# A change to a kernel

A Trainium2 kernel in raw Bass. Each change is traced through the code before it is run; then its result is given, and at the end why.

## The inputs

From the reference program:

~~~python
D_MODEL = 1024
BATCH = 1
SEQ = 512
DEPTH = 2
DEC_BATCH = 8
DEC_SEQ = 8
PAST_LEN = 1024
PAGE_SIZE = 128
N_A_LAYERS = (DEPTH + 1) // 2
N_C_LAYERS = DEPTH // 2
MIX_WIDTH = D_MODEL
S5_WIDTH = MIX_WIDTH // 2
S5_GROUP = 16
S5_GROUPS = S5_WIDTH // S5_GROUP
S5_STATE = 64
S5_DT_MIN = 0.001
S5_DT_MAX = 0.1
MOBA_HEADS = 8
MOBA_HEAD_DIM = (MIX_WIDTH - S5_WIDTH) // MOBA_HEADS
MOBA_BLOCK = 256
MOBA_TOPK = 3
MOBA_QCHUNK = 16
ROPE_THETA = 500000.0
ROPE_DIM = MOBA_HEAD_DIM // 4
HGRN_WIDTH = MIX_WIDTH // 2
HGRN_HEADS = 4
HGRN_HEAD_DIM = HGRN_WIDTH // HGRN_HEADS
HGRN_CHUNK = 64
SB_HEADS = 8
SB_HEAD_DIM = (MIX_WIDTH - HGRN_WIDTH) // SB_HEADS
SB_QBLOCK = 128
IN_A = S5_WIDTH + 3 * MOBA_HEADS * MOBA_HEAD_DIM
IN_C = 4 * HGRN_WIDTH + 3 * SB_HEADS * SB_HEAD_DIM
D_FF = 2816
CONV_W = 3
PLE_DIM = 256
POOL_NUM = 5
POOL_DEN = 4
EPS = 1e-6
NEG = -1e30
kernel_name = 'hybrid_s5_moba_hgrn2_stickbreak_step'
~~~

The reference program's inputs, by name, type and shape:

~~~text
x_prompt: float32 [1, 512, 1024]
x_sample: float32 [8, 8, 1024]
p_prompt: float32 [2, 1, 512, 256]
p_sample: float32 [2, 8, 8, 256]
cache_moba_k: float32 [1, 80, 128, 8, 64]
cache_moba_v: float32 [1, 80, 128, 8, 64]
state_s5_re: float32 [1, 8, 32, 64]
state_s5_im: float32 [1, 8, 32, 64]
state_hgrn: float32 [1, 8, 4, 128, 128]
cache_sb_k: float32 [1, 80, 128, 8, 64]
cache_sb_v: float32 [1, 80, 128, 8, 64]
state_ffn: float32 [2, 8, 2, 5632]
page_table: int32 [8, 8]
g_mix_pre: float32 [2, 1024]
g_mix_post: float32 [2, 1024]
g_ffn_pre: float32 [2, 1024]
g_ffn_post: float32 [2, 1024]
w_ffn_up: float32 [2, 1024, 5632]
w_ffn_conv: float32 [2, 3, 5632]
b_ffn_conv: float32 [2, 5632]
w_ffn_down: float32 [2, 2816, 1024]
w_ple_proj: float32 [2, 256, 1024]
w_ple_gate: float32 [2, 1024, 1024]
g_ple: float32 [2, 1024]
w_in_a: float32 [1, 1024, 2048]
w_out_a: float32 [1, 1024, 1024]
s5_a_re: float32 [1, 32, 64]
s5_a_im: float32 [1, 32, 64]
s5_log_dt: float32 [1, 32]
s5_b_re: float32 [1, 32, 64, 16]
s5_b_im: float32 [1, 32, 64, 16]
s5_c_re: float32 [1, 32, 16, 64]
s5_c_im: float32 [1, 32, 16, 64]
s5_d: float32 [1, 32, 16]
s5_w_glu: float32 [1, 512, 512]
s5_b_glu: float32 [1, 512]
w_in_c: float32 [1, 1024, 3584]
w_out_c: float32 [1, 1024, 1024]
hgrn_lb: float32 [2, 512]
g_hgrn_norm: float32 [1, 128]
~~~

## The kernel

This version passes the check below. Parts that the changes do not touch are left out, as marked.

~~~python
from contextlib import ExitStack
import concourse.bass as bass
import numpy as np
from concourse import mybir
F32 = mybir.dt.float32
F32R = mybir.dt.float32r
I32 = mybir.dt.int32
ALU = mybir.AluOpType
ACT = mybir.ActivationFunctionType
AXX = mybir.AxisListType.X
P = 128
D = 1024
KD = D // P
TP = 512
NB = 8
TS = 8
NS = NB * TS
T = TP + NS
# ... lines 19 to 21 left out
FT = DFF // P
PLE = 256
PAST = 1024
PAGE = 128
NPG = PAST // PAGE
NH = 8
HD = 64
# ... lines 29 to 36 left out
HH = 4
CL = 128
NCL = TP // CL
LEVELS = [64, 32, 16, 8, 4, 2, 1]
EPS = 1e-6
NEG = -1e30
ATT_SCALE = HD ** -0.5
# ... lines 44 to 47 left out
RAW = 4
# ... lines 49 to 59 left out
LCON = [{"cos": 0, "sin": T, "causal": 2 * T, "new": 2 * T + P},
        {"reset": 0, "level": T, "causal": T + 7 * 64, "new": T + 7 * 64 + P}]
NLCON = 2 * T + P + NB // 2 * NS
def build(nc, A):
    with ExitStack() as ctx:
        def sb(name, cols, dt=F32, parts=P):
            return ctx.enter_context(nc.sbuf_tensor("sb_" + name, [parts, cols], dt))
        def sem(name):
            return ctx.enter_context(nc.semaphore(name))
# ... lines 69 to 82 left out
        lcon = sb("lcon", NLCON)
        vec = sb("vec", DEPTH * NVEC)
        small = sb("small", 64)
        rstd = sb("rstd", T)
        pages = sb("pages", NB * NPG, I32, 1)
        arena = sb2("arena", 26300)
        psum = ctx.enter_context(nc.psum_tensor("psum", [P, 8, 512], F32))
        h = h_sb[:, :].rearrange("p (k t) -> p k t", k=KD)
        a = a_sb[:, :].rearrange("p (k t) -> p k t", k=KD)
        y = y_sb[:, :].rearrange("p (k t) -> p k t", k=KD)
# ... lines 93 to 99 stand in the diff
        eps_col = small[:, 0:1]
        one_col = small[:, 1:2]
# ... lines 102 to 105 left out
        def cut(at, n):
            return arena[:, at:at + n]
        def vcol(layer, name, k=0):
            c = layer * NVEC + VEC[name] + k
            return vec[:, c:c + 1]
        pe_stage, act_stage, dve_stage = sem("pe_stage"), sem("act_stage"), sem("dve_stage")
        x_in, con_in, lcon_in, pages_in = (sem(x) for x in ("x_in", "con_in", "lcon_in", "pages_in"))
        slab_in = [sem(f"slab_in{i}") for i in range(RING)]
        acc_ready = sem("acc_ready")
        raw_in = [sem(f"raw_in{i}") for i in range(RAW)]
        draw_in = [sem(f"draw_in{i}") for i in range(DRING)]
        wh_ready, wl_ready, xh_ready, xl_ready, part_done, h_new = (
            sem(x) for x in ("wh_ready", "wl_ready", "xh_ready", "xl_ready", "part_done", "h_new"))
        dve_step, act_step = sem("dve_step"), sem("act_step")
        sq_ready, rs_ready = sem("sq_ready"), sem("rs_ready")
        stored = sem("stored")
# ... lines 122 to 124 left out
            def do(self, ins):
                self.n += 1
                ins.then_inc(self.s, 1)
                self.eng.wait_ge(self.s, self.base + self.n)
# ... lines 129 to 134 left out
        class Engine:
# ... lines 136 to 141 left out
            def fence(self):
                self.eng.drain().then_inc(self.own, 1)
                self.stage += 1
                for s in (pe_stage, act_stage, dve_stage):
                    self.eng.wait_ge(s, self.stage)
        block = ctx.enter_context(nc.Block())
        _c = [0]
        def take(n):
            _c[0] += n
            return _c[0] - n
        zq_at = take(8 * T)
        zqk = cut(zq_at, 8 * T).rearrange("p (m t) -> p m t", m=8)
        vt = cut(take(4 * 512), 4 * 512).rearrange("p (i n) -> p i n", i=4)
        vs = cut(take(512), 512)
# ... lines 156 to 188 left out
        copied = {"act": sem("act_copied"), "dve": sem("dve_copied")}
# ... lines 190 to 197 left out
            def next(self, by="act"):
                s, held = self.n % 4, self.last[self.n % 4]
                self.n += 1
                self.count[by] += 1
                self.last[s] = (copied[by], self.count[by])
                return Tile(s, self.n, self.last[s], held)
# ... lines 204 to 253 left out
        def act_split_rhs(e, src, high, after=None):
# ... lines 255 to 266 left out
        def act_split_slab(e, n, used, off=0):
# ... lines 268 to 302 left out
        def act_norm(e, acc, src, sq, fresh=False):
# ... lines 304 to 316 left out
        def dve_norm(e, acc, src, dst, layer, gain, residual=False, ready=None):
# ... lines 318 to 341 left out
        (dt, adt, mag, mag8, kf, r, r2, sn, cs, nr, den, rden, crr, cii, u0, u1) = tiny[:16]
# ... lines 343 to 536 left out
        def pe_s5_states(e, acc):
# ... lines 538 to 560 left out
            for j in range(4):
                t = acc.next("act")
                wait_emptied(e, t)
                for g2 in range(2):
                    r0 = 64 * g2
# ... lines 566 to 641 left out
        def sp_s5_states(ld):
            ld.sp.wait_ge(mt_zero, 1)
            for j in range(4):
                ld.sp.wait_ge(kp_full, j + 1)
# ... lines 646 to 648 left out
        def pe_s5_out(e, acc):
# ... lines 650 to 653 left out
            for j in range(5):
                if j < 4:
                    t = acc.next("act")
                    wait_emptied(e, t)
                    for g2 in range(2):
                        r0 = 64 * g2
# ... lines 660 to 687 left out
        def act_s5_out(e, acc):
            for what, j, t in s5_out_tiles(acc):
# ... lines 690 to 695 left out
                else:
                    e.eng.activation(y[:, j, :].rearrange("p (c b s) -> p b s c", b=2, s=4),
                                     pair(t.s).rearrange("p b (s c) -> p b s c", s=4),
                                     ACT.Copy).then_inc(copied["act"], 1)
        def pe_glu(e, acc):
            for m in range(4):
# ... lines 702 to 705 left out
                mm_tile(e, pair(t.s), slabs[:, m // 2, 4 * (m % 2):4 * (m % 2) + 4], y, 4).then_inc(acc_ready, 1)
# ... lines 707 to 724 left out
        _c[0] = mixer_free
        kv_at = take(2 * NPG * 512)
        tmp_at = kv_at + 2 * NPG * 512
# ... lines 728 to 742 stand in the diff
                    r0, c, n = 64 * (hh % 2), hh // 2, P * (i + 1)
                    if u >= 2:
                        pe.wait_ge(prob_ready, u - 1)
                    pe.matmul(psum[:, u % 2, 0:n], zqk[r0:r0 + 64, c, i * P:(i + 1) * P], zqk[r0:r0 + 64, 4 + c, 0:n],
                              start=True, stop=True).then_inc(sco_ready, 1)
                if 1 <= u <= len(UNITS):
# ... lines 749 to 752 left out
                    for j in range(i + 1):
                        last = pe.transpose(psum[:, 2 + (u - 1) % 2, j * P:(j + 1) * P],
                                            pb[(u - 1) % 2][:, j * P:(j + 1) * P], ident)
                    last.then_inc(ptr_ready, 1)
                if u >= 2:
# ... lines 758 to 776 stand in the diff
                    n = P * (i + 1)
# ... lines 778 to 780 left out
                    act.activation(pb[u % 2][:, 0:n], psum[:, u % 2, 0:n], ACT.Exp, scale=ATT_SCALE,
                                   bias=stat[:, 2 + u % 2:3 + u % 2], accum_out=stat[:, 4 + u % 2:5 + u % 2])\
                       .then_inc(prob_ready, 1)
                if u >= 1:
# ... lines 785 to 788 left out
                    act.activation(ptb[(u - 1) % 2][:, 0:i + 1, :], psum[:, 2 + (u - 1) % 2, 0:P * (i + 1)]
# ... lines 790 to 798 stand in the diff
                    hh, i = UNITS[u]
# ... lines 800 to 808 left out
                if u >= 1:
                    w = u - 1
                    n = P * (UNITS[w][1] + 1)
                    v.wait_ge(prob_ready, w + 1)
# ... lines 813 to 965 stand in the diff
        ub = [cut(take(TU), TU) for _ in range(4)]
        cb = [cut(take(T), T) for _ in range(4)]
        fst = cut(take(2 * FT * NB * 2), 2 * FT * NB * 2).rearrange("p (m b j) -> p m b j", m=2 * FT, b=NB)
        fo_at = take(2 * FT * 18)
        fo = cut(fo_at, 2 * FT * 18).rearrange("p (m x) -> p m x", m=2 * FT)
        assert _c[0] <= 26300, _c[0]
        ptile = cut(0, 2 * T).rearrange("p (k t) -> p k t", k=2)
        fst_in, pt_in = sem("fst_in"), sem("pt_in")
        conv_a, conv_d, geg_ready, x_new = sem("conv_a"), sem("conv_d"), sem("geg_ready"), sem("x_new")
# ... lines 975 to 990 left out
        def sp_dense(ld, slot0, slabs_n, at, per=1):
# ... lines 992 to 1046 left out
        def act_up(e, acc):
# ... lines 1048 to 1053 left out
            def split_slab(i, n):
                act.wait_ge(raw_in[n % RAW], 16 * (raws[n % RAW] + 1 + n // RAW) + i * (16 * RING // RAW))
# ... lines 1056 to 1129 left out
        def sp_up(ld, n0):
            sp = ld.sp
# ... lines 1132 to 1160 left out
        def act_split_down(e, n, used=None):
# ... lines 1162 to 1278 left out
        _c[0] = mixer_free
        def heads(at, n=T):
# ... lines 1281 to 1284 left out
        s0_at = take(NB * HH * P)
        s0 = cut(s0_at, NB * HH * P).rearrange("p (b h v) -> p b h v", b=NB, h=HH)
        sp_state = cut(take(HH * P), HH * P).rearrange("p (h v) -> p h v", h=HH)
        att_at = take(HH * NCL * P)
# ... lines 1289 to 1361 left out
        def pe_hgrn(e):
# ... lines 1363 to 1371 left out
            for i, w in enumerate(LEVELS):
                pe.wait_ge(qk_ready, i + 1)
                b0 = 5 if i % 2 == 0 else 0
# ... lines 1375 to 1415 left out
            for hh in range(HH):
                b0 = 5 if hh % 2 == 0 else 0
# ... lines 1418 to 1432 left out
        def act_hgrn(e):
# ... lines 1434 to 1454 left out
            e.st.do(act.activation(ex.rearrange("p h (a n) -> p (h a) n", a=2), psum[:, :, 0:HALF], ACT.Ln,
                                   scale=1.0 / P, bias=eps_col))
            act.activation(ex, ex, ACT.Exp, scale=-0.5).then_inc(exa_ready, 1)
        def dve_hgrn(e):
# ... lines 1459 to 1462 left out
            for hh in range(HH):
                do(v.tensor_tensor_scan(out=bh[:, hh, :], data0=lcon[:, L["reset"]:L["reset"] + T], data1=bh[:, hh, :],
                                        initial=0.0, op0=ALU.mult, op1=ALU.add))
# ... lines 1466 to 1471 left out
            def add_level(i):
                w = LEVELS[i]
                b0 = 5 if i % 2 == 0 else 0
# ... lines 1475 to 1487 left out
            for i, w in enumerate(LEVELS):
                cols = T if w <= TS // 2 else TP
                def blocks(z):
# ... lines 1491 to 1494 left out
                tt(xx[:, :, :, 0:w], ref, bb[:, :, :, 0:w], ALU.subtract).then_inc(ex_ready, 1)
# ... lines 1496 to 1519 left out
            for c in range(NCL):
# ... lines 1521 to 1523 left out
                for hh in range(HH):
                    new = psum[:, 5 + c % 2, hh * P:(hh + 1) * P]
# ... lines 1526 to 1533 left out
            for hh in range(HH):
                b0 = 5 if hh % 2 == 0 else 0
                v.wait_ge(sk_mm, hh + 1)
                for b in range(NB):
                    at = TP + (b + 1) * TS - 1
                    last = v.scalar_tensor_tensor(s0[:, b, hh, :], s0[:, b, hh, :], ex[:, hh, at:at + 1],
                                                  psum[:, b0 + b // 4, (b % 4) * P:(b % 4 + 1) * P], ALU.mult, ALU.add)
                last.then_inc(sk_new, 1)
            v.wait_ge(exa_ready, len(LEVELS) + 2)
            g = vec[:, NVEC + VEC["g_hgrn"]:NVEC + VEC["g_hgrn"] + 1]
# ... lines 1544 to 1559 stand in the diff
                    r0, c, n = 64 * (hh % 2), hh // 2, TP - P * j
                    if u >= 2:
                        pe.wait_ge(zc_ready, u - 1)
                    pe.matmul(psum[:, u % 2, 0:n], zqk[r0:r0 + 64, 4 + c, j * P:(j + 1) * P], zqk[r0:r0 + 64, c, j * P:TP],
                              start=True, stop=True).then_inc(zs_ready, 1)
                if 1 <= u <= len(SBU):
# ... lines 1566 to 1572 left out
                    if j < 3:
                        pe.matmul(psum[:, 2 + b, P:n], tri, s_t[b][:, P:n], start=True, stop=False)
                        last = pe.matmul(psum[:, 2 + b, P:n], ones, r_t[b][:, P:n], start=False, stop=True)
                    last.then_inc(tt_ready, 1)
                if u >= 2:
# ... lines 1578 to 1593 stand in the diff
                    act.wait_ge(zs_ready, u + 1)
                    if u >= 2:
                        act.wait_ge(d_ready, u - 1)
                    act.activation(z_t[b][:, 0:n], psum[:, b, 0:n], ACT.Copy, scale=ATT_SCALE).then_inc(zc_ready, 1)
                if 1 <= u <= len(SBU):
# ... lines 1599 to 1601 left out
                    act.activation(e_t[b][:, 0:n], e_t[b][:, 0:n], ACT.Ln, bias=one_col).then_inc(l_ready, 1)
                if u >= 2:
                    n, b = TP - P * SBU[u - 2][1], u % 2
                    act.wait_ge(d_ready, u - 1)
# ... lines 1606 to 1617 stand in the diff
                    n, b = TP - P * SBU[u - 2][1], u % 2
                    v.wait_ge(tt_ready, u - 1)
                    if u >= 4:
                        v.wait_ge(ow_ready, u - 3)
                    tt(w_t[b][:, 0:n], z_t[b][:, 0:n], psum[:, 2 + b, 0:n], ALU.subtract).then_inc(d_ready, 1)
# ... lines 1623 to 1628 left out
                if 1 <= u <= len(SBU):
# ... lines 1630 to 1639 left out
                    if j:
                        r = r_t[1 - b]
# ... lines 1642 to 1681 stand in the diff
            sp.dma_start(h, A["x"].rearrange("(k p) t -> p k t", p=P)).then_inc(x_in, 16)
            sp.dma_start(con[:, :], A["con"]).then_inc(con_in, 16)
            sp.dma_start(vec[:, :], A["vec"]).then_inc(con_in, 16)
            sp.dma_start(small[:, :], A["small"]).then_inc(con_in, 16)
            sp.dma_start(lcon[:, :], A["lcon"][0]).then_inc(lcon_in, 16)
            for dst, name in S5_LOADS:
                sp.dma_start(dst, A[name]).then_inc(s5_in, 16)
# ... lines 1689 to 1696 left out
            sp.dma_start(pages[0:1, :], A["pages"]).then_inc(pages_in, 16)
            sp.wait_ge(pages_in, 16)
            for s in (pe_stage, act_stage, dve_stage):
                sp.wait_ge(s, 4)
# ... lines 1701 to 1713 stand in the diff
            sp.wait_ge(pe_stage, LAST)
            sp.wait_ge(act_stage, LAST)
            sp.wait_ge(dve_stage, LAST)
            stores = 0
            for dst, src in OUT:
                sp.dma_start(dst, src).then_inc(y_stored, 16)
                stores += 16
            sp.wait_ge(y_stored, stores)
        @block.gpsimd
        def _(eng):
            def ended(stage):
                for s in (pe_stage, act_stage, dve_stage):
                    eng.wait_ge(s, stage)
            def store(dst, src):
                eng.dma_start(dst, src).then_inc(stored, 16)
                eng_stores[0] += 16
            eng_stores = [0]
            ended(3)
            store(A["o_mk"], zqk[:, 4:8, :])
            store(A["o_mv"][0:TP].rearrange("(i p) n -> p i n", p=P), vt)
# ... lines 1734 to 1760 stand in the diff
        def _(eng):
            e, acc = Engine(eng, act_stage, act_step), Acc()
# ... lines 1763 to 1771 left out
            act_glu(e, acc)
# ... lines 1773 to 1780 stand in the diff
            act_proj_c(e, acc)
# ... lines 1782 to 1791 stand in the diff
        @block.vector
        def _(eng):
# ... lines 1794 to 1805 left out
            for _ in s5_out_tiles(acc):
                pass
            dve_glu(e, acc)
# ... lines 1809 to 1816 stand in the diff
            dve_proj_c(e, acc)
            e.fence()
# ... lines 1819 to 1828 stand in the diff
        @block.tensor
        def _(eng):
# ... lines 1831 to 1839 left out
            eng.wait_ge(copied["act"], acc.count["act"])
            pe_glu(e, acc)
# ... lines 1842 to 1849 stand in the diff
            e.fence()
# ... lines 1851 to 1858 stand in the diff
def tiles(v):
    return np.asarray(v).reshape(-1, P).T
def shape_constants():
# ... lines 1862 to 1871 left out
    lcon = np.zeros((2, P, NLCON), np.float32)
# ... lines 1873 to 1884 left out
    def new(ok):
# ... lines 1886 to 1904 left out
def lay_out(x):
    A = {}
# ... lines 1907 to 1941 left out
    rows, down = [], []
# ... lines 1943 to 1961 left out
def kernel(**inputs):
# ... lines 1963 to 1966 left out
    A = {n: nc.dram_tensor(n, v.shape, mybir.dt.from_np(v.dtype), kind="ExternalInput").ap() for n, v in arrays.items()}
    for n, shape in OUTS.items():
        A[n] = nc.dram_tensor(n, shape, F32, kind="ExternalOutput").ap()
    build(nc, A)
    r = run_bass_kernel_spmd(nc, [arrays], core_ids=[0]).results[0]
    def keys(v, n):
# ... lines 1973 to 1989 left out
~~~

## The check

Each version is built for the chip and then run in the instruction-level simulator with its race detector on. The run must end, and the outputs must be finite and agree with the reference within bounds. A version can fail by a data race, a semaphore race, a deadlock, NaN or inf, wrong values, a read of memory that it has not written, or a refusal by the build. The simulator fills memory that was never written with NaN and refuses most reads of bytes that still belong to an earlier tile.

## Change 1, to the kernel above

~~~diff
--- before.py
+++ after.py
@@ -93,7 +93,7 @@
         wx = arena[:, 26300 - 4 * SLAB:26300].rearrange("p (s k n) -> p s k n", s=4, k=KD)
         slabs = ring[:, :].rearrange("p (s k n) -> p s k n", s=RING, k=KD)
         dslabs = ring[:, 0:DRING * DSLAB].rearrange("p (s k n) -> p s k n", s=DRING, k=11)
-        split = [(slabs[:, 4 + 2 * i], slabs[:, 5 + 2 * i]) for i in range(2)] + [(wx[:, 2 * i], wx[:, 2 * i + 1]) for i in range(2)]
+        split = [(z[:, at + 2 * i], z[:, at + 1 + 2 * i]) for z, at in ((slabs, RAW), (wx, 0)) for i in range(2)]
         dsplit = [[z[:, at + i * DSLAB:at + (i + 1) * DSLAB].rearrange("p (k n) -> p k n", k=11) for i in range(2)]
                   for z, at in ((ring, DRING * DSLAB), (y_sb, 0))]
         ident, ones, rot, tri = (con[:, CON[x]:CON[x] + P] for x in ("ident", "ones", "rot", "tri"))
@@ -728,15 +728,133 @@
         kv = [z.rearrange("p (g n) -> p g n", g=NPG) for z in (
             cut(kv_at, NPG * 512), cut(kv_at + NPG * 512, NPG * 512),
             ring[:, RAW * SLAB:RING * SLAB], a_sb[:, 0:NPG * 512])]
-        assert _c[0] == tmp_at
-        pb = [cut(tmp_at + i * 512, 512) for i in range(2)]
-        ptb = [cut(tmp_at + (2 + i) * 512, 512).rearrange("p (j n) -> p j n", j=4) for i in range(2)]
+        NPAIR = NB // 2
+        KEYS = PAST + NS
+        _c[0] = tmp_at
+        qz_at = take(4 * NPAIR * 2 * 32)
+        qz_flat = cut(qz_at, 4 * NPAIR * 2 * 32)
+        qz = qz_flat.rearrange("p (c i s x) -> p c i s x", c=4, i=NPAIR, s=2)
+        wz = cut(take(KEYS), KEYS)
+        we = cut(take(KEYS), KEYS)
+        wt = cut(take(9 * P), 9 * P).rearrange("p (g n) -> p g n", g=9)
+        osb = cut(take(2 * P), 2 * P)
+        sst = cut(take(40), 40)
+        unit_at = _c[0]
+        s_new, s_newt, s_out = psum[:, 7, 0:NS], psum[0:NS, 7, NS:NS + P], psum[:, 7, NS + P:NS + 3 * P]
+        def between(pieces, u, last, due):
+            for x in range(u, 8 * NPAIR + 16) if u == last else [u]:
+                for i, p in enumerate(pieces):
+                    for d in due:
+                        if 8 * i + d == x:
+                            next(p, None)
+        kv_in = [sem(f"kv_in{i}") for i in range(4)]
+        queries, k_used, v_used, z_copied, bias_ready, sw_ready, wt_full, wt_ready, rden_ready, o_scaled, ot_full, y_copied = (
+            sem(x) for x in ("queries", "k_used", "v_used", "z_copied", "bias_ready", "sw_ready", "wt_full", "wt_ready",
+                             "rden_ready", "o_scaled", "ot_full", "y_copied"))
+        neg_ready, soft_ready, sub_ready = sem("neg_ready"), sem("soft_ready"), sem("sub_ready")
+        def sp_stream(eng, keys, values, layer):
+            def pair_of(i, n):
+                for s in range(2):
+                    ids = [eng.value_load(pages[0:1, bass.ds((2 * i + s) * NPG + g, 1)], min_val=0,
+                                          max_val=keys.shape[0] - 1) for g in range(NPG)]
+                    for cache, at, used in ((keys, s, k_used), (values, 2 + s, v_used)):
+                        if n is not None:
+                            eng.wait_ge(used, n + s)
+                        for g in range(NPG):
+                            src = cache[bass.ds(ids[g], 1)]
+                            src = src.rearrange("a p n -> p (a n)") if len(cache.shape) == 3 else \
+                                src.rearrange("a p c n -> p (a c n)")
+                            eng.dma_start(kv[at][:, g, :], src).then_inc(kv_in[at], 16)
+            pair_of(0, NB * layer - 1 if layer else None)
+            with eng.Fori(1, NPAIR) as i:
+                pair_of(i, NB * layer - 1 + 2 * i)
+        def pe_sample_pair(e, layer, i):
+            pe = e.eng
+            n = NPAIR * layer + i
+            if i == 0:
+                pe.wait_ge(queries, layer + 1)
+            for s in range(2):
+                pe.wait_ge(kv_in[s], 16 * NPG * (n + 1))
+                keys = kv[s].rearrange("p g (c n) -> p g c n", c=4)
+                for half in range(2):
+                    for c in range(4):
+                        last = pe.matmul(psum[32 * c:32 * c + 32, 5 + half, :], qz[:, c, i, s, :],
+                                         keys[:, 4 * half:4 * half + 4, c, :], start=(s == 0), stop=(s == 1))
+                if s == 1:
+                    if n >= 1:
+                        pe.wait_ge(y_copied, n)
+                    for z in range(2):
+                        for c in range(4):
+                            last = pe.matmul(s_new[32 * c:32 * c + 32], qz[:, c, i, z, :], zqk[:, 4 + c, TP:T],
+                                             start=(z == 0), stop=(z == 1))
+                last.then_inc(k_used, 1)
+                yield
+            pe.wait_ge(sw_ready, n + 1)
+            for g in range(NPG):
+                pe.transpose(psum[:, 5 + g // 4, (g % 4) * P:(g % 4 + 1) * P], wz[:, g * P:(g + 1) * P], ident)
+            pe.transpose(s_newt, wz[:, PAST:KEYS], ident).then_inc(wt_full, 1)
+            yield
+            pe.wait_ge(wt_ready, n + 1)
+            for s in range(2):
+                pe.wait_ge(kv_in[2 + s], 16 * NPG * (n + 1))
+                for g in range(NPG + 1):
+                    rows = P if g < NPG else NS
+                    v = kv[2 + s][:, g, :] if g < NPG else vs
+                    for c in range(4):
+                        last = pe.matmul(s_out[32 * c:32 * c + 32, s * P:(s + 1) * P],
+                                         wt[0:rows, g, 32 * c:32 * c + 32], v[0:rows, c * P:(c + 1) * P],
+                                         start=(g == 0), stop=(g == NPG))
+                last.then_inc(v_used, 1)
+                yield
+            pe.wait_ge(o_scaled, n + 1)
+            for s in range(2):
+                last = pe.transpose(s_out[:, s * P:(s + 1) * P], osb[:, s * P:(s + 1) * P], ident)
+            last.then_inc(ot_full, 1)
+            yield
+        def act_turned(e, n):
+            act = e.eng
+            act.wait_ge(wt_full, n + 1)
+            if n >= 1:
+                act.wait_ge(v_used, 2 * n)
+            act.activation(wt[:, 0:NPG, :].rearrange("p (a g) n -> p a (g n)", a=2), psum[:, 5:7, :], ACT.Copy)
+            act.activation(wt[0:NS, NPG, :], s_newt, ACT.Copy).then_inc(wt_ready, 1)
+        def dve_queries(e):
+            v = e.eng
+            e.st.do(v.memset(qz_flat, 0.0))
+            q = zqk[:, 0:4, TP:T].rearrange("p c (i s t) -> p c i s t", s=2, t=TS)
+            for s in range(2):
+                for g in range(2):
+                    at = 16 * s + 8 * g
+                    e.st.do(v.tensor_copy(qz[64 * g:64 * g + 64, :, :, s, at:at + TS], q[64 * g:64 * g + 64, :, :, s, :]))
+            v.drain().then_inc(queries, 1)
+        def dve_outputs(e, i, n, rden):
+            v = e.eng
+            v.wait_ge(v_used, 2 * n + 2)
+            if n >= 1:
+                v.wait_ge(ot_full, n)
+            if rden is None:
+                v.tensor_copy(osb, s_out).then_inc(o_scaled, 1)
+            else:
+                v.tensor_scalar(osb, s_out, rden, None, ALU.mult).then_inc(o_scaled, 1)
+            yield
+            v.wait_ge(ot_full, n + 1)
+            for s in range(2):
+                for g in range(2):
+                    at = TP + (2 * i + s) * TS
+                    o = s_out[64 * g:64 * g + 64, s * P:(s + 1) * P].rearrange("p (c x) -> p c x", c=4)
+                    last = v.tensor_copy(y[64 * g:64 * g + 64, 4:8, at:at + TS], o[:, :, 16 * s + 8 * g:16 * s + 8 * g + TS])
+            last.then_inc(y_copied, 1)
+            yield
+        pb = [cut(unit_at + i * 512, 512) for i in range(2)]
+        ptb = [cut(unit_at + (2 + i) * 512, 512).rearrange("p (j n) -> p j n", j=4) for i in range(2)]
         stat = small[:, 8:64]
         sco_ready, nmx_ready, prob_ready, pn_ready, ptr_ready, pt_ready, o_unit, o_copied = (
             sem(x) for x in ("sco_ready", "nmx_ready", "prob_ready", "pn_ready", "ptr_ready", "pt_ready", "o_unit", "o_copied"))
         UNITS = [(hh, i) for hh in range(NH) for i in range(4)]
+        DUE_A = {"pe": (4, 7, 9, 10, 11, 13), "act": (8, 9), "dve": (8, 12, 14)}
         def pe_moba_prompt(e):
             pe = e.eng
+            samples = [pe_sample_pair(e, 0, i) for i in range(NPAIR)]
             for u in range(len(UNITS) + 2):
                 if u < len(UNITS):
                     hh, i = UNITS[u]
@@ -758,19 +876,22 @@
                     hh, i = UNITS[u - 2]
                     r0, c = 64 * (hh % 2), hh // 2
                     pe.wait_ge(pt_ready, u - 1)
-                    if hh % 2 == 0 and i == 0 and c >= 2:
-                        pe.wait_ge(o_copied, c - 1)
+                    if hh % 2 == 0 and i == 0 and c >= 1:
+                        pe.wait_ge(o_copied, c)
                     for j in range(i + 1):
-                        last = pe.matmul(psum[r0:r0 + 64, 4 + c % 2, i * P:(i + 1) * P],
+                        last = pe.matmul(psum[r0:r0 + 64, 4, i * P:(i + 1) * P],
                                          vt[:, j, hh * HD:(hh + 1) * HD], ptb[u % 2][:, j, :],
                                          start=(j == 0), stop=(j == i))
                     last.then_inc(o_unit, 1)
+                between(samples, u, len(UNITS) + 1, DUE_A["pe"])
         def act_moba_prompt(e):
             act = e.eng
             def copy_out(c):
                 act.wait_ge(o_unit, 8 * (c + 1))
-                act.activation(y[:, 4 + c, 0:TP], psum[:, 4 + c % 2, :], ACT.Copy).then_inc(o_copied, 1)
+                act.activation(y[:, 4 + c, 0:TP], psum[:, 4, :], ACT.Copy).then_inc(o_copied, 1)
             act.wait_ge(stored, 16 * 5)
+            act.preload_act_table_set("natural_log_exp_and_others")
+            samples = [act_moba_sample(e, i) for i in range(NPAIR)]
             for u in range(len(UNITS) + 1):
                 if u < len(UNITS):
                     hh, i = UNITS[u]
@@ -790,9 +911,14 @@
                                    .rearrange("p (j n) -> p j n", j=i + 1), ACT.Copy).then_inc(pt_ready, 1)
                 if u >= 9 and (u - 9) % 8 == 0:
                     copy_out((u - 9) // 8)
-            copy_out(3)
+                if u == len(UNITS):
+                    copy_out(3)
+                between(samples, u, len(UNITS), DUE_A["act"])
         def dve_moba_prompt(e):
             v, do = e.eng, e.st.do
+            v.wait_ge(stored, 16 * 5)
+            dve_queries(e)
+            samples = [dve_moba_sample(e, i) for i in range(NPAIR)]
             causal = lcon[:, LCON[0]["causal"]:LCON[0]["causal"] + P]
             for u in range(len(UNITS) + 1):
                 if u < len(UNITS):
@@ -813,153 +939,48 @@
                     do(v.reciprocal(stat[:, 6 + w % 2:7 + w % 2], stat[:, 4 + w % 2:5 + w % 2]))
                     v.tensor_scalar(pb[w % 2][:, 0:n], pb[w % 2][:, 0:n], stat[:, 6 + w % 2:7 + w % 2], None, ALU.mult)\
                      .then_inc(pn_ready, 1)
-        NPAIR = NB // 2
-        KEYS = PAST + NS
-        _c[0] = tmp_at
-        qz_at = take(4 * NPAIR * 2 * 32)
-        qz_flat = cut(qz_at, 4 * NPAIR * 2 * 32)
-        qz = qz_flat.rearrange("p (c i s x) -> p c i s x", c=4, i=NPAIR, s=2)
-        wz = [cut(take(KEYS), KEYS) for _ in range(2)]
-        we = [cut(take(KEYS), KEYS) for _ in range(2)]
-        wt = [cut(take(9 * P), 9 * P).rearrange("p (g n) -> p g n", g=9) for _ in range(2)]
-        osb = cut(take(2 * P), 2 * P)
-        sst = [cut(take(40), 40) for _ in range(2)]
-        assert _c[0] <= 26300, _c[0]
-        kv_in = [sem(f"kv_in{i}") for i in range(4)]
-        queries, k_used, v_used, z_copied, bias_ready, sw_ready, wt_full, wt_ready, rden_ready, o_scaled, ot_full, y_copied = (
-            sem(x) for x in ("queries", "k_used", "v_used", "z_copied", "bias_ready", "sw_ready", "wt_full", "wt_ready",
-                             "rden_ready", "o_scaled", "ot_full", "y_copied"))
-        neg_ready, soft_ready, sub_ready = sem("neg_ready"), sem("soft_ready"), sem("sub_ready")
-        def sp_stream(eng, keys, values, layer):
-            def pair_of(i, n):
-                for s in range(2):
-                    ids = [eng.value_load(pages[0:1, bass.ds((2 * i + s) * NPG + g, 1)], min_val=0,
-                                          max_val=keys.shape[0] - 1) for g in range(NPG)]
-                    for cache, at, used in ((keys, s, k_used), (values, 2 + s, v_used)):
-                        if n is not None:
-                            eng.wait_ge(used, n + s)
-                        for g in range(NPG):
-                            src = cache[bass.ds(ids[g], 1)]
-                            src = src.rearrange("a p n -> p (a n)") if len(cache.shape) == 3 else \
-                                src.rearrange("a p c n -> p (a c n)")
-                            eng.dma_start(kv[at][:, g, :], src).then_inc(kv_in[at], 16)
-            pair_of(0, NB * layer - 1 if layer else None)
-            with eng.Fori(1, NPAIR) as i:
-                pair_of(i, NB * layer - 1 + 2 * i)
-        def pe_samples(e, layer):
-            pe = e.eng
-            pe.wait_ge(queries, layer + 1)
-            for i in range(NPAIR):
-                n = NPAIR * layer + i
-                b0 = 3 * (i % 2)
-                for s in range(2):
-                    for c in range(4):
-                        pe.matmul(psum[32 * c:32 * c + 32, b0 + 2, 0:NS], qz[:, c, i, s, :], zqk[:, 4 + c, TP:T],
-                                  start=(s == 0), stop=(s == 1))
-                for s in range(2):
-                    pe.wait_ge(kv_in[s], 16 * NPG * (n + 1))
-                    keys = kv[s].rearrange("p g (c n) -> p g c n", c=4)
-                    for half in range(2):
-                        for c in range(4):
-                            last = pe.matmul(psum[32 * c:32 * c + 32, b0 + half, :], qz[:, c, i, s, :],
-                                             keys[:, 4 * half:4 * half + 4, c, :], start=(s == 0), stop=(s == 1))
-                    last.then_inc(k_used, 1)
-                pe.wait_ge(sw_ready, n + 1)
-                for g in range(NPG):
-                    pe.transpose(psum[:, b0 + g // 4, (g % 4) * P:(g % 4 + 1) * P], wz[i % 2][:, g * P:(g + 1) * P], ident)
-                pe.transpose(psum[0:NS, b0 + 2, 0:P], wz[i % 2][:, PAST:KEYS], ident).then_inc(wt_full, 1)
-                pe.wait_ge(wt_ready, n + 1)
-                if n >= 1:
-                    pe.wait_ge(o_scaled, n)
-                for s in range(2):
-                    pe.wait_ge(kv_in[2 + s], 16 * NPG * (n + 1))
-                    for g in range(NPG + 1):
-                        rows = P if g < NPG else NS
-                        v = kv[2 + s][:, g, :] if g < NPG else vs
-                        for c in range(4):
-                            last = pe.matmul(psum[32 * c:32 * c + 32, 6, s * P:(s + 1) * P],
-                                             wt[i % 2][0:rows, g, 32 * c:32 * c + 32], v[0:rows, c * P:(c + 1) * P],
-                                             start=(g == 0), stop=(g == NPG))
-                    last.then_inc(v_used, 1)
-                pe.wait_ge(o_scaled, n + 1)
-                if n >= 1:
-                    pe.wait_ge(y_copied, n)
-                for s in range(2):
-                    last = pe.transpose(psum[:, 7, s * P:(s + 1) * P], osb[:, s * P:(s + 1) * P], ident)
-                last.then_inc(ot_full, 1)
-        def act_turned(e, i, n):
-            act = e.eng
-            b0 = 3 * (i % 2)
-            act.wait_ge(wt_full, n + 1)
-            act.activation(wt[i % 2][:, 0:NPG, :].rearrange("p (a g) n -> p a (g n)", a=2), psum[:, b0:b0 + 2, :], ACT.Copy)
-            act.activation(wt[i % 2][0:NS, NPG, :], psum[0:NS, b0 + 2, 0:P], ACT.Copy).then_inc(wt_ready, 1)
-        def dve_queries(e):
-            v = e.eng
-            e.st.do(v.memset(qz_flat, 0.0))
-            q = zqk[:, 0:4, TP:T].rearrange("p c (i s t) -> p c i s t", s=2, t=TS)
-            for s in range(2):
-                for g in range(2):
-                    at = 16 * s + 8 * g
-                    e.st.do(v.tensor_copy(qz[64 * g:64 * g + 64, :, :, s, at:at + TS], q[64 * g:64 * g + 64, :, :, s, :]))
-            v.drain().then_inc(queries, 1)
-        def dve_outputs(e, i, n, rden):
-            v = e.eng
-            v.wait_ge(v_used, 2 * n + 2)
-            if n >= 1:
-                v.wait_ge(ot_full, n)
-            if rden is None:
-                v.tensor_copy(osb, psum[:, 6, 0:2 * P]).then_inc(o_scaled, 1)
-            else:
-                v.tensor_scalar(osb, psum[:, 6, 0:2 * P], rden, None, ALU.mult).then_inc(o_scaled, 1)
-            v.wait_ge(ot_full, n + 1)
-            for s in range(2):
-                for g in range(2):
-                    at = TP + (2 * i + s) * TS
-                    o = psum[64 * g:64 * g + 64, 7, s * P:(s + 1) * P].rearrange("p (c x) -> p c x", c=4)
-                    last = v.tensor_copy(y[64 * g:64 * g + 64, 4:8, at:at + TS], o[:, :, 16 * s + 8 * g:16 * s + 8 * g + TS])
-            last.then_inc(y_copied, 1)
-        def act_moba_sample(e):
-            act = e.eng
-            act.preload_act_table_set("natural_log_exp_and_others")
-            for i in range(NPAIR):
-                b0, w, m = 3 * (i % 2), wz[i % 2], sst[i % 2]
-                act.wait_ge(bias_ready, i + 1)
-                for j in range(4):
-                    act.activation(w[:, 256 * j:256 * j + 256], psum[:, b0 + j // 2, 256 * (j % 2):256 * (j % 2) + 256],
-                                   ACT.Exp, scale=ATT_SCALE, bias=m[:, 20 + j:21 + j], accum_out=m[:, 24 + j:25 + j])
-                act.activation(w[:, PAST:KEYS], w[:, PAST:KEYS], ACT.Exp, bias=m[:, 19:20], accum_out=m[:, 28:29])\
-                   .then_inc(sw_ready, 1)
-                act_turned(e, i, i)
-        def dve_moba_sample(e):
-            v, do = e.eng, e.st.do
+                between(samples, u, len(UNITS), DUE_A["dve"])
+        def act_moba_sample(e, i):
+            act, w, m = e.eng, wz, sst
+            act.wait_ge(bias_ready, i + 1)
+            for j in range(4):
+                act.activation(w[:, 256 * j:256 * j + 256], psum[:, 5 + j // 2, 256 * (j % 2):256 * (j % 2) + 256],
+                               ACT.Exp, scale=ATT_SCALE, bias=m[:, 20 + j:21 + j], accum_out=m[:, 24 + j:25 + j])
+            act.activation(w[:, PAST:KEYS], w[:, PAST:KEYS], ACT.Exp, bias=m[:, 19:20], accum_out=m[:, 28:29])\
+               .then_inc(sw_ready, 1)
+            yield
+            act_turned(e, i)
+            yield
+        def dve_moba_sample(e, i):
+            v, do, w, m = e.eng, e.st.do, wz, sst
             tt = v.tensor_tensor
-            dve_queries(e)
-            for i in range(NPAIR):
-                b0, w, m = 3 * (i % 2), wz[i % 2], sst[i % 2]
-                sums, eq, late, pen, mx, nmx, bias, den = (m[:, 0:4], m[:, 4:8], m[:, 8:12], m[:, 12:16], m[:, 30:36],
-                                                           m[:, 19:20], m[:, 20:24], m[:, 24:29])
-                v.wait_ge(k_used, 2 * i + 2)
-                new = lcon[:, LCON[0]["new"] + NS * i:LCON[0]["new"] + NS * (i + 1)]
-                do(v.scalar_tensor_tensor(w[:, PAST:KEYS], psum[:, b0 + 2, 0:NS], ATT_SCALE, new, ALU.mult, ALU.add))
-                blocks = psum[:, b0:b0 + 2, :].rearrange("p b n -> p (b n)").rearrange("p (j x) -> p j x", j=4)
-                do(v.tensor_reduce(sums, blocks, AXX, ALU.add))
-                do(v.tensor_reduce(mx[:, 0:4], blocks, AXX, ALU.max))
-                do(v.tensor_reduce(mx[:, 4:5], w[:, PAST:KEYS], AXX, ALU.max))
-                do(v.tensor_reduce(m[:, 16:17], sums, AXX, ALU.min))
-                do(v.tensor_scalar(eq, sums, m[:, 16:17], None, ALU.is_le))
-                do(v.memset(late[:, 3:4], 0.0))
-                for j in (2, 1, 0):
-                    do(tt(late[:, j:j + 1], late[:, j + 1:j + 2], eq[:, j + 1:j + 2], ALU.max))
-                do(tt(eq, eq, late, ALU.is_gt))
-                do(v.tensor_scalar(pen, eq, NEG, None, ALU.mult))
-                do(v.scalar_tensor_tensor(mx[:, 0:4], mx[:, 0:4], ATT_SCALE, pen, ALU.mult, ALU.add))
-                do(v.tensor_reduce(m[:, 17:18], mx[:, 0:5], AXX, ALU.max))
-                do(v.tensor_scalar(nmx, m[:, 17:18], -1.0, None, ALU.mult))
-                v.tensor_scalar(bias, pen, nmx, None, ALU.add).then_inc(bias_ready, 1)
-                v.wait_ge(sw_ready, i + 1)
-                do(v.tensor_reduce(m[:, 18:19], den, AXX, ALU.add))
-                do(v.reciprocal(m[:, 29:30], m[:, 18:19]))
-                dve_outputs(e, i, i, m[:, 29:30])
+            sums, eq, late, pen, mx, nmx, bias, den = (m[:, 0:4], m[:, 4:8], m[:, 8:12], m[:, 12:16], m[:, 30:36],
+                                                       m[:, 19:20], m[:, 20:24], m[:, 24:29])
+            v.wait_ge(k_used, 2 * i + 2)
+            if i >= 1:
+                v.wait_ge(wt_full, i)
+            new = lcon[:, LCON[0]["new"] + NS * i:LCON[0]["new"] + NS * (i + 1)]
+            do(v.scalar_tensor_tensor(w[:, PAST:KEYS], s_new, ATT_SCALE, new, ALU.mult, ALU.add))
+            blocks = psum[:, 5:7, :].rearrange("p b n -> p (b n)").rearrange("p (j x) -> p j x", j=4)
+            do(v.tensor_reduce(sums, blocks, AXX, ALU.add))
+            do(v.tensor_reduce(mx[:, 0:4], blocks, AXX, ALU.max))
+            do(v.tensor_reduce(mx[:, 4:5], w[:, PAST:KEYS], AXX, ALU.max))
+            do(v.tensor_reduce(m[:, 16:17], sums, AXX, ALU.min))
+            do(v.tensor_scalar(eq, sums, m[:, 16:17], None, ALU.is_le))
+            do(v.memset(late[:, 3:4], 0.0))
+            for j in (2, 1, 0):
+                do(tt(late[:, j:j + 1], late[:, j + 1:j + 2], eq[:, j + 1:j + 2], ALU.max))
+            do(tt(eq, eq, late, ALU.is_gt))
+            do(v.tensor_scalar(pen, eq, NEG, None, ALU.mult))
+            do(v.scalar_tensor_tensor(mx[:, 0:4], mx[:, 0:4], ATT_SCALE, pen, ALU.mult, ALU.add))
+            do(v.tensor_reduce(m[:, 17:18], mx[:, 0:5], AXX, ALU.max))
+            do(v.tensor_scalar(nmx, m[:, 17:18], -1.0, None, ALU.mult))
+            v.tensor_scalar(bias, pen, nmx, None, ALU.add).then_inc(bias_ready, 1)
+            yield
+            v.wait_ge(sw_ready, i + 1)
+            do(v.tensor_reduce(m[:, 18:19], den, AXX, ALU.add))
+            do(v.reciprocal(m[:, 29:30], m[:, 18:19]))
+            yield from dve_outputs(e, i, i, m[:, 29:30])
         ff = cut(0, FT * T).rearrange("p (m t) -> p m t", m=FT)
         _c[0] = FT * T
         TU = 2 + TP + NB * (2 + TS)
@@ -1544,16 +1565,17 @@
             f = "p h t -> p (h t)"
             do(v.scalar_tensor_tensor(y_sb[:, 0:HH * T], kh.rearrange(f), g, ex.rearrange(f), ALU.mult, ALU.mult))
             do(tt(y_sb[:, 0:HH * T], y_sb[:, 0:HH * T], gh.rearrange(f), ALU.mult))
-        z_t, e_t, s_t = ([cut(tmp_at + (2 * j + i) * 512, 512) for i in range(2)] for j in range(3))
-        assert tmp_at + 3072 <= s0_at
-        r_t = [cut(att_at + i * 512, 512) for i in range(2)]
-        w_t = [cut(att_at + 1024, 512), rstd[:, 0:512]]
+        z_t, e_t, s_t, r_t = ([cut(unit_at + (2 * j + i) * 512, 512) for i in range(2)] for j in range(4))
+        w_t = [cut(unit_at + 4096, 512), rstd[:, 0:512]]
+        assert unit_at + 4096 + 512 <= 26300
+        DUE_C = {"pe": (4, 7, 11, 12, 13, 14), "act": (8, 9, 10, 11), "dve": (8, 10, 13, 15)}
         zs_ready, zc_ready, nz_ready, l_ready, sp_ready, tt_ready, d_ready, w_ready, ow_ready, ocp_ready = (
             sem(x) for x in ("zs_ready", "zc_ready", "nz_ready", "l_ready", "sp_ready", "tt_ready", "d_ready", "w_ready",
                              "ow_ready", "ocp_ready"))
         SBU = [(hh, j) for hh in range(NH) for j in (3, 2, 1, 0)]
         def pe_sb_prompt(e):
             pe = e.eng
+            samples = [pe_sample_pair(e, 1, i) for i in range(NPAIR)]
             for u in range(len(SBU) + 2):
                 if u < len(SBU):
                     hh, j = SBU[u]
@@ -1578,16 +1600,18 @@
                     hh, j = SBU[u - 2]
                     r0, c, n = 64 * (hh % 2), hh // 2, TP - P * j
                     pe.wait_ge(w_ready, u - 1)
-                    if hh % 2 == 0 and j == 3 and c >= 2:
-                        pe.wait_ge(ocp_ready, c - 1)
-                    pe.matmul(psum[r0:r0 + 64, 4 + c % 2, j * P:TP], vt[:, j, hh * HD:(hh + 1) * HD], w_t[u % 2][:, 0:n],
+                    if hh % 2 == 0 and j == 3 and c >= 1:
+                        pe.wait_ge(ocp_ready, c)
+                    pe.matmul(psum[r0:r0 + 64, 4, j * P:TP], vt[:, j, hh * HD:(hh + 1) * HD], w_t[u % 2][:, 0:n],
                               start=(j == 3), stop=True, skip_group_check=True).then_inc(ow_ready, 1)
+                between(samples, u, len(SBU) + 1, DUE_C["pe"])
         def act_sb_prompt(e):
             act = e.eng
             act.preload_act_table_set("natural_log_exp_and_others")
             def copy_out(c):
                 act.wait_ge(ow_ready, 8 * (c + 1))
-                act.activation(y[:, 4 + c, 0:TP], psum[:, 4 + c % 2, :], ACT.Copy).then_inc(ocp_ready, 1)
+                act.activation(y[:, 4 + c, 0:TP], psum[:, 4, :], ACT.Copy).then_inc(ocp_ready, 1)
+            samples = [act_sb_sample(e, i) for i in range(NPAIR)]
             for u in range(len(SBU) + 2):
                 if u < len(SBU):
                     n, b = TP - P * SBU[u][1], u % 2
@@ -1606,12 +1630,14 @@
                     if u >= 4:
                         act.wait_ge(ow_ready, u - 3)
                     act.activation(w_t[b][:, 0:n], w_t[b][:, 0:n], ACT.Exp).then_inc(w_ready, 1)
-                if u >= 11 and (u - 11) % 8 == 0:
-                    copy_out((u - 11) // 8)
-            copy_out(3)
+                if u >= 9 and (u - 9) % 8 == 0:
+                    copy_out((u - 9) // 8)
+                between(samples, u, len(SBU) + 1, DUE_C["act"])
         def dve_sb_prompt(e):
             v, do = e.eng, e.st.do
             tt = v.tensor_tensor
+            dve_queries(e)
+            samples = [dve_sb_sample(e, i) for i in range(NPAIR)]
             causal = lcon[:, LCON[1]["causal"]:LCON[1]["causal"] + P]
             for u in range(len(SBU) + 2):
                 if u >= 2:
@@ -1642,40 +1668,41 @@
                         do(v.tensor_copy(r[:, P:2 * P], s_t[b][:, 0:P]))
                         if j < 3:
                             do(tt(r[:, 2 * P:n + P], s_t[b][:, P:n], r_t[b][:, P:n], ALU.add))
-        def act_sb_sample(e):
-            act = e.eng
-            act.preload_act_table_set("natural_log_exp_and_others")
-            for i in range(NPAIR):
-                b0, z, x = 3 * (i % 2), wz[i % 2], we[i % 2]
-                act.wait_ge(k_used, NB + 2 * i + 2)
-                act.activation(z[:, 0:PAST].rearrange("p (a n) -> p a n", a=2), psum[:, b0:b0 + 2, :], ACT.Copy,
-                               scale=ATT_SCALE).then_inc(z_copied, 1)
-                act.wait_ge(neg_ready, i + 1)
-                e.st.do(act.activation(x, x, ACT.Exp))
-                act.activation(x, x, ACT.Ln, bias=one_col).then_inc(soft_ready, 1)
-                act.wait_ge(sub_ready, i + 1)
-                act.activation(z, z, ACT.Exp).then_inc(sw_ready, 1)
-                act_turned(e, i, NPAIR + i)
-        def dve_sb_sample(e):
-            v, do = e.eng, e.st.do
+                between(samples, u, len(SBU) + 1, DUE_C["dve"])
+        def act_sb_sample(e, i):
+            act, z, x = e.eng, wz, we
+            act.wait_ge(k_used, NB + 2 * i + 2)
+            act.activation(z[:, 0:PAST].rearrange("p (a n) -> p a n", a=2), psum[:, 5:7, :], ACT.Copy,
+                           scale=ATT_SCALE).then_inc(z_copied, 1)
+            yield
+            act.wait_ge(neg_ready, i + 1)
+            e.st.do(act.activation(x, x, ACT.Exp))
+            act.activation(x, x, ACT.Ln, bias=one_col).then_inc(soft_ready, 1)
+            yield
+            act.wait_ge(sub_ready, i + 1)
+            act.activation(z, z, ACT.Exp).then_inc(sw_ready, 1)
+            yield
+            act_turned(e, NPAIR + i)
+            yield
+        def dve_sb_sample(e, i):
+            v, do, z, x = e.eng, e.st.do, wz, we
             tt, stt = v.tensor_tensor, v.scalar_tensor_tensor
-            dve_queries(e)
-            ones_row = one_col.to_broadcast([P, KEYS])
-            for i in range(NPAIR):
-                b0, z, x = 3 * (i % 2), wz[i % 2], we[i % 2]
-                v.wait_ge(k_used, NB + 2 * i + 2)
-                new = lcon[:, LCON[1]["new"] + NS * i:LCON[1]["new"] + NS * (i + 1)]
-                do(stt(z[:, PAST:KEYS], psum[:, b0 + 2, 0:NS], ATT_SCALE, new, ALU.mult, ALU.add))
-                v.wait_ge(z_copied, i + 1)
-                stt(x, z, -1.0, z, ALU.mult, ALU.min).then_inc(neg_ready, 1)
-                v.wait_ge(soft_ready, i + 1)
-                do(stt(x, z, 0.0, x, ALU.max, ALU.add))
-                do(v.tensor_tensor_scan(out=x[:, ::-1], data0=ones_row, data1=x[:, ::-1], initial=0.0,
-                                        op0=ALU.mult, op1=ALU.add))
-                tt(z, z, x, ALU.subtract).then_inc(sub_ready, 1)
-                dve_outputs(e, i, NPAIR + i, None)
+            v.wait_ge(k_used, NB + 2 * i + 2)
+            v.wait_ge(wt_full, NPAIR + i)
+            new = lcon[:, LCON[1]["new"] + NS * i:LCON[1]["new"] + NS * (i + 1)]
+            do(stt(z[:, PAST:KEYS], s_new, ATT_SCALE, new, ALU.mult, ALU.add))
+            v.wait_ge(z_copied, i + 1)
+            stt(x, z, -1.0, z, ALU.mult, ALU.min).then_inc(neg_ready, 1)
+            yield
+            v.wait_ge(soft_ready, i + 1)
+            do(stt(x, z, 0.0, x, ALU.max, ALU.add))
+            do(v.tensor_tensor_scan(out=x[:, ::-1], data0=one_col.to_broadcast([P, KEYS]), data1=x[:, ::-1], initial=0.0,
+                                    op0=ALU.mult, op1=ALU.add))
+            tt(z, z, x, ALU.subtract).then_inc(sub_ready, 1)
+            yield
+            yield from dve_outputs(e, i, NPAIR + i, None)
         y_stored = sem("y_stored")
-        LAST = 19
+        LAST = 17
         OUT = [(A["o_h"].rearrange("(k p) t -> p k t", p=P), h)]
         @block.sync
         def _(sp):
@@ -1701,13 +1728,13 @@
             sp_stream(sp, A["moba_k"], A["moba_v"], 0)
             at = sp_layer_end(ld, at)
             for s in (pe_stage, act_stage, dve_stage):
-                sp.wait_ge(s, 6)
+                sp.wait_ge(s, 5)
             sp.dma_start(lcon[:, :], A["lcon"][1]).then_inc(lcon_in, 16)
             sp_proj_c(ld, at + 1)
             at += 1 + 30
             sp_split_first(ld)
             for s in (pe_stage, act_stage, dve_stage):
-                sp.wait_ge(s, 12)
+                sp.wait_ge(s, 11)
             sp.wait_ge(stored, 16 * 11)
             sp_stream(sp, A["sb_k"], A["sb_v"], 1)
             sp_layer_end(ld, at)
@@ -1734,27 +1761,27 @@
             store(A["o_mv"][TP:T], vs[0:NS, :])
             store(A["o_s5r"], s5o[0])
             store(A["o_s5i"], s5o[1])
-            ended(6)
+            ended(5)
             eng.dma_start(fst, A["ffn_st"][0]).then_inc(fst_in, 16)
+            ended(7)
+            store(A["o_ffn"][0], fo)
             ended(8)
-            store(A["o_ffn"][0], fo)
-            ended(9)
             eng.dma_start(ptile, A["p"][0].rearrange("(k p) t -> p k t", p=P)).then_inc(pt_in, 16)
-            ended(11)
+            ended(10)
             eng.wait_ge(stored, 16 * 6)
             eng.dma_start(s0, A["hgrn_st"]).then_inc(hg_in, 16)
             store(A["o_sk"], zqk[:, 4:8, :])
             store(A["o_sv"][0:TP].rearrange("(i p) n -> p i n", p=P), vt)
             store(A["o_sv"][TP:T], vs[0:NS, :])
-            ended(12)
+            ended(11)
             store(A["o_hg"][:, 0:HH, :], sp_state)
             store(A["o_hg"][:, HH:, :].rearrange("p (b h) v -> p b h v", b=NB), s0)
-            ended(14)
+            ended(12)
             eng.wait_ge(stored, 16 * 11)
             eng.dma_start(fst, A["ffn_st"][1]).then_inc(fst_in, 16)
-            ended(16)
+            ended(14)
             store(A["o_ffn"][1], fo)
-            ended(17)
+            ended(15)
             eng.dma_start(ptile, A["p"][1].rearrange("(k p) t -> p k t", p=P)).then_inc(pt_in, 16)
             eng.wait_ge(stored, eng_stores[0])
         @block.scalar
@@ -1773,8 +1800,6 @@
             e.fence()
             act_moba_prompt(e)
             e.fence()
-            act_moba_sample(e)
-            e.fence()
             act_layer_end(e, acc, 0)
             act_pre_norm(e, acc)
             eng.wait_ge(stored, 16 * 6)
@@ -1782,10 +1807,8 @@
             e.fence()
             act_hgrn(e)
             e.fence()
+            eng.wait_ge(stored, 16 * 11)
             act_sb_prompt(e)
-            e.fence()
-            eng.wait_ge(stored, 16 * 11)
-            act_sb_sample(e)
             e.fence()
             act_layer_end(e, acc, 1)
             e.fence()
@@ -1809,8 +1832,6 @@
             e.fence()
             dve_moba_prompt(e)
             e.fence()
-            dve_moba_sample(e)
-            e.fence()
             dve_layer_end(e, acc, 0)
             dve_norm(e, acc, h, y, 1, "g_mix_pre", ready=x_new)
             eng.wait_ge(stored, 16 * 6)
@@ -1819,10 +1840,8 @@
             eng.wait_ge(lcon_in, 32)
             dve_hgrn(e)
             e.fence()
+            eng.wait_ge(stored, 16 * 11)
             dve_sb_prompt(e)
-            e.fence()
-            eng.wait_ge(stored, 16 * 11)
-            dve_sb_sample(e)
             e.fence()
             dve_layer_end(e, acc, 1)
             e.fence()
@@ -1842,8 +1861,6 @@
             e.fence()
             pe_moba_prompt(e)
             e.fence()
-            pe_samples(e, 0)
-            e.fence()
             pe_layer_end(e, acc)
             pe_norm(e, acc, a)
             pe_proj_c(e, acc)
@@ -1851,8 +1868,6 @@
             pe_hgrn(e)
             e.fence()
             pe_sb_prompt(e)
-            e.fence()
-            pe_samples(e, 1)
             e.fence()
             pe_layer_end(e, acc)
             e.fence()
~~~

### Trace

1. Hunks in order.
 - `split`: comprehension over `slabs` and `wx`.
 - Arena: sample buffers at `tmp_at` become single (`wz`, `we`, `wt`, `sst`). `unit_at` follows, with `pb`/`ptb` there. Sample PSUM is now banks 5-6 plus three parts of bank 7.
 - `pe_sample_pair`, `act_moba_sample`, `dve_moba_sample`, `dve_outputs` become generators, advanced by `between` with `DUE_A`.
 - Prompt output uses bank 4 only; the `o_copied` wait is one column earlier. DVE gains `stored` 80 and `dve_queries` before its units.
 - SB: `z_t,e_t,s_t,r_t` and `w_t[0]` at `unit_at`, output in bank 4, `DUE_C`, generators.
 - Two fences go: `LAST` 19 to 17 and stage constants change. The `stored` 16*11 waits move before the SB prompt.

2. `split`. With `RAW = 4`, `slabs` gives (4,5),(6,7); `wx` gives (0,1),(2,3). The list is the same as before.

3. Space. 1024 + 1088 + 1088 + 1152 + 256 + 40 = 4648 columns to `unit_at`. SB adds 4608, so `tmp_at + 9256 <= 26300` needs `tmp_at <= 17044`. `mixer_free` is not printed. The deleted assert held `tmp_at + 3072 <= s0_at`, and `s0` 4096, `sp_state` 512, `att` 2048 sit above `s0_at`. If those fit the arena, `s0_at <= 19644` and `tmp_at <= 16572`. The top is then at most 25828, which closes the sum. The MoBA units need only 2048 past `unit_at`.

4. Do the new SB buffers overwrite `s0`/`sp_state` while they are being stored? They may overlap them. Stores number 5, then 6 (`o_ffn`), 9 (`o_sk`, two `o_sv`), 11 (`o_hg` twice). ACT and DVE both run `eng.wait_ge(stored, 16 * 11)` before the prompt; PE writes only PSUM; SP waits for the same count. The twelfth store comes after `ended(14)`, so 176 means all eleven. In layer 0 both writers wait for 80, and the sixth store follows `ended(7)`. Closed.

5. Stage numbers. Moba was 5 and 6, now 5. `proj_c` 11 becomes 10, hgrn 12 becomes 11, SB 13/14 becomes 12, the end 19 becomes 17. The layer-end stages 8,9 become 7,8, and 16,17 become 14,15. Every printed wait after 5 drops by one in layer 0 and by two after SB. `lcon[1]` loads at 5, after all samples of layer 0. `fst` loads at 5 and 12, likewise. Any literal inside the omitted layer-end functions cannot be judged.

6. Yields against dues. PE yields 6 times and both tables list 6. ACT moba has 2 for (8,9); DVE moba 2 + 1 outer = 1 + 2 = 3 for (8,12,14). ACT SB has 4 for four dues. DVE SB has 2 + 2 = 4 for (8,10,13,15). The tail runs x up to 47; the largest due is 24 + 15 = 39. No step is dropped. `next` in `between` is the builtin; the other is a method of a class.

7. MoBA deadlock. The main parts of trip u need only main parts of trip u or earlier on the other engines, and samples follow them. Pair 0:
 - PE 4 and 7 give `k_used` 1, 2. DVE 8 gives `bias_ready` 1, ACT 8 `sw_ready` 1, PE 9 `wt_full`.
 - ACT 9 gives `wt_ready`, PE 10 and 11 `v_used` 1, 2, DVE 12 `o_scaled`, PE 13 `ot_full`, DVE 14 `y_copied` 1.
 - PE 15, pair 1's second step, waits `y_copied` 1, already due at 14.
 The middle pair 2 is the same with 16 added. Last: pair 3's `s_new` at PE 31 needs `y_copied` 3 from DVE 30.

8. MoBA tail. ACT at u=32 blocks in `copy_out(3)` on `o_unit` 32, given by PE trip 33. Does PE need an ACT sample first? No PE due equals 32, since 8i+d=32 has no solution in its table. PE trip 33 needs `pt_ready` 32, which ACT issued before `copy_out`. PE's samples from 33 come after its main part. ACT is then freed. Closed.

9. SB deadlock. DVE 8 needs `z_copied` (ACT 8) and `wt_full` 4+i (PE at 8i+3). The chain is ACT 9, DVE 10, ACT 10, PE 11, ACT 11, PE 12, 13, DVE 13, PE 14, DVE 15. PE 15 of the next pair waits for `y_copied` from DVE 15, which needs only PE 14. At x=12 PE takes pair 0's d=12 before pair 1's d=4. `copy_out` at ACT u=9 wants `ow_ready` 8: PE trip 9 needs `w_ready` 8, issued earlier in that same ACT trip. At u=33, c=3, 32 arrives from PE trip 33. PE trip 10 waits `ocp_ready` 1 from ACT 9. Acyclic.

10. SP stream. Pair 1 waits `k_used` 1, `v_used` 1, then 2 and 2. `v_used` 1 comes at PE 10 (12 in SB), while PE first needs pair 1's keys at 12. In SB at x=12 the `v_used` increment precedes the `kv_in[0]` wait, by piece order. The second key buffer is needed at 15. In layer 1 the start values 7 and 8 are already met. Closed.

11. Bank 7 holds `s_new` 0:64, `s_newt` 64:192, `s_out` 192:448. The Trainium skill's PSUM page makes any two engines on one bank and quadrant a collision, even at disjoint columns. The order is:
 - PE writes `s_new` after `y_copied` n; DVE reads it, then `bias_ready` or `sub_ready` leads to `sw_ready`, and only then PE writes `s_newt`.
 - ACT reads `s_newt`; PE's `s_out` waits `wt_ready`.
 - DVE reads `s_out` after `v_used` 2n+2; PE transposes after `o_scaled`; DVE reads after `ot_full`.
 The engines alternate, and next-pair `s_new` waits for the last read.

12. Bits of bank 7. `start` clears the bank's bits in the quadrant, not its data, by the same page. `s_new` is a finished pair of matmuls per 32-row quadrant. The `s=1` group of `s_out` opens after `s=0` ended. No group is open in a quadrant when another starts there. Banks 5-6 keep the s=0 partial across trips, but intervening PE work writes only banks 0-4, plus at x=13 the previous pair's bank 7. Closed.

13. Banks 5-6. The next pair's first keys follow PE's own wait on `wt_ready`, which follows ACT's reads. DVE's reductions precede `bias_ready`; ACT's exponentials precede `sw_ready`; PE overwrites after it. SB's ACT copy also precedes it. Closed.

14. Bank 4. MoBA unit 8 waits `o_copied` 1, given after all eight units of column 0. SB's j=3 start clears its two quadrants; j=2 then overwrites columns 256:384 and adds on 384:512. Odd heads use the other quadrants. Correct values.

15. Single SBUF buffers. `wz`: DVE waits `wt_full` of the prior pair; ACT in SB waits `k_used`, issued after those transposes, and had itself waited for `wt_full` in `act_turned`. `wt`: `v_used` 2n. `osb`: `ot_full` n. `we`: `soft_ready`, then DVE's last read gives `sub_ready`, which leads through `sw_ready` to the `wt_full` that DVE waits for before its rewrite. `sst`: ACT's use ends at `sw_ready`, which DVE meets before the next pair. `qz` is fully memset and fenced from PE by `queries`.

16. First reads: `wt[0:NS, NPG]` is read with `rows = NS`; `wz` and `osb` are written whole. Transpose of `wz[:, PAST:KEYS]` fits the [64,128] output.

17. Weighing. No fault appears in the printed lines. The riskiest access is PE's `s_new` write into bank 7 beside the prior pair's output copies, closed by `pe.wait_ge(y_copied, n)`. What remains is unseen stage literals and `mixer_free`. The forecast is a pass.

Verdict before the run: it passes the check (chance of passing: 88 in 100).

### Result

The version passed the check.

## Why change 1 passed

A near version failed with a data race:

~~~text
PsumBankConflict: PSUM bank conflict (core 0): DVE READ(psum) and the earlier PE WRITE(psum) both use PSUM bank 7, partitions 0-31, and nothing orders them: the earlier instruction is PE instruction #987 and engine DVE is only synchronized with PE instructions through #975.
Prior Instruction I-9035 :  PE Matmult out=[dt.float32@psum_set+3584:[[4096, 32], [1, 64]]] in=[dt.float32@sb_arena_set+2816:[[26300, 128], [1, 64]], dt.float32@sb_arena_set+15456:[[26300, 128], [1, 32]]] start_tensor_calc=False stop_tensor_calc=True tile_size=(128, 32) tile_position=(0, 0) 
[cut]
~~~

From that version to this one:

~~~diff
--- before.py
+++ after.py
@@ -775,8 +775,4 @@
                 pe.wait_ge(queries, layer + 1)
             for s in range(2):
-                for c in range(4):
-                    pe.matmul(s_new[32 * c:32 * c + 32], qz[:, c, i, s, :], zqk[:, 4 + c, TP:T],
-                              start=(s == 0), stop=(s == 1))
-            for s in range(2):
                 pe.wait_ge(kv_in[s], 16 * NPG * (n + 1))
                 keys = kv[s].rearrange("p g (c n) -> p g c n", c=4)
@@ -785,4 +781,11 @@
                         last = pe.matmul(psum[32 * c:32 * c + 32, 5 + half, :], qz[:, c, i, s, :],
                                          keys[:, 4 * half:4 * half + 4, c, :], start=(s == 0), stop=(s == 1))
+                if s == 1:
+                    if n >= 1:
+                        pe.wait_ge(y_copied, n)
+                    for z in range(2):
+                        for c in range(4):
+                            last = pe.matmul(s_new[32 * c:32 * c + 32], qz[:, c, i, z, :], zqk[:, 4 + c, TP:T],
+                                             start=(z == 0), stop=(z == 1))
                 last.then_inc(k_used, 1)
                 yield
@@ -790,6 +793,4 @@
             for g in range(NPG):
                 pe.transpose(psum[:, 5 + g // 4, (g % 4) * P:(g % 4 + 1) * P], wz[:, g * P:(g + 1) * P], ident)
-            if n >= 1:
-                pe.wait_ge(y_copied, n)
             pe.transpose(s_newt, wz[:, PAST:KEYS], ident).then_inc(wt_full, 1)
             yield
@@ -1568,5 +1569,5 @@
         w_t = [cut(unit_at + 4096, 512), rstd[:, 0:512]]
         assert unit_at + 4096 + 512 <= 26300
-        DUE_C = {"pe": (4, 7, 11, 12, 13, 15), "act": (8, 9, 10, 11), "dve": (8, 10, 14, 16)}
+        DUE_C = {"pe": (4, 7, 11, 12, 13, 14), "act": (8, 9, 10, 11), "dve": (8, 10, 13, 15)}
         zs_ready, zc_ready, nz_ready, l_ready, sp_ready, tt_ready, d_ready, w_ready, ow_ready, ocp_ready = (
             sem(x) for x in ("zs_ready", "zc_ready", "nz_ready", "l_ready", "sp_ready", "tt_ready", "d_ready", "w_ready",
~~~

The easiest place to break is PSUM bank 7, which holds `s_new`, `s_newt` and `s_out` for every pair. Pair i's key step (due 4) and pair i-1's output reads fall in nearby trips, so `s_new` of the next pair could be written while DVE still reads `s_out` of the last.

The near version did this: its `s_new` matmuls stood before the key loop, and `pe.wait_ge(y_copied, n)` came only before the `s_newt` transpose. The message names a PE matmul of 64 columns at offset 3584 = 7 × 512, the start of bank 7 (its moving operand, 2816, is `zqk[:, 4, TP:T]`), as unordered with a DVE read. That read is likely one in `dve_outputs`; the message does not print it. Different columns do not help: the message and the Trainium skill's PSUM page both judge by bank and 32 partitions.

In this version the matmuls sit under `if s == 1:` behind `pe.wait_ge(y_copied, n)`. The `y_copied` increment rides on the last DVE copy of the previous pair, which also follows that pair's read of `s_out` into `osb`. In SB the wait falls at PE trip 15, and `DUE_C` now gives DVE's last piece at 15 and PE's last at 14. The old 15 and 16 would probably have locked there (not run).

On a chip. No chip run of this version is shown, and a pass in the simulator leaves that open.

The trace in hindsight. The forecast was right. Step 11 decided it, with step 17 naming the line: `s_new` follows `y_copied`, and later bank 7 users alternate through semaphores.

Step 12 is false in one count: "plus at x=13 the previous pair's bank 7". In SB, pair 1's partial stands from trip 12 to 15, and pair 0's bank 7 work falls at 13 (`s_out`, s = 1) and 14 (the transposes). Neither touches banks 5-6, so its finding stands. Step 7's general rule, that main parts need only main parts of the same trip or earlier, fails once: ACT's `copy_out(3)` at trip 32 needs PE trip 33, the case that step 8 then closes.

Step 5 left stage literals inside omitted functions open, and steps 7 and 9 took part of the prompt trips on unprinted lines. The pass settles these for the simulator, along with the space bound in step 3.

To carry over. When parts used by several engines are packed into one PSUM bank and their work is interleaved, check that each early PE write waits for the previous round's last read of any column of that bank and quadrant. When such a wait moves earlier, recheck that the signalling piece is due by the waiting trip.
